# A change to a kernel

A Trainium2 kernel in raw Bass. Each change is traced through the code before it is run; then its result is given, and at the end why.

## The inputs

From the reference program:

~~~python
D_MODEL = 2048
BATCH = 1
SEQ = 256
DEPTH = 2
DEC_BATCH = 8
DEC_SEQ = 1
PAST_LEN = 2048
PAGE_SIZE = 128
RW_HD = 64
RW_W = D_MODEL // 4
RW_HEADS = RW_W // RW_HD
RW_LORA_W = 64
RW_LORA_A = 64
RW_LORA_V = 32
RW_LORA_G = 128
RW_P = 3 * RW_W + RW_LORA_W + RW_LORA_A + RW_LORA_G
RW_GN_EPS = 64e-5
RET_V = 128
RET_QK = 64
RET_W = 3 * D_MODEL // 8
RET_HEADS = RET_W // RET_V
RET_P = 2 * RET_HEADS * RET_QK + 2 * RET_W
ML_V = 128
ML_QK = 64
ML_W = D_MODEL - RW_W - RET_W
ML_HEADS = ML_W // ML_V
ML_P = 2 * ML_HEADS * ML_QK + 2 * ML_W + 2 * ML_HEADS
ML_GATE_CAP = 15.0
MIX_W = RW_W + RET_W + ML_W
P_TOTAL = RW_P + RET_P + ML_P
D_FF = ((8 * D_MODEL + 3 * 256 - 1) // (3 * 256)) * 256
CHUNK = 128
ROPE_BASE = 10000.0
LN_EPS = 1e-5
NORM_EPS = 1e-6
ALPHA = (2 * DEPTH) ** 0.25
BETA = (8 * DEPTH) ** -0.25
kernel_name = 'hymba_rwkv7_retnet_mlstm_step'
~~~

The reference program's inputs, by name, type and shape:

~~~text
x_prompt: float32 [1, 256, 2048]
x_sample: float32 [8, 1, 2048]
state_rw_shift: float32 [2, 8, 2048]
state_rw_wkv: float32 [2, 8, 8, 64, 64]
state_ret: float32 [2, 8, 6, 64, 128]
state_ml_c: float32 [2, 8, 6, 64, 128]
state_ml_n: float32 [2, 8, 6, 64]
state_ml_m: float32 [2, 8, 6]
ln0_g: float32 [2048]
ln0_b: float32 [2048]
w_in: float32 [2, 2048, 6412]
rw_mu: float32 [2, 1792]
rw_w0: float32 [2, 512]
rw_w2: float32 [2, 64, 512]
rw_a0: float32 [2, 512]
rw_a2: float32 [2, 64, 512]
rw_g2: float32 [2, 128, 512]
rw_kk: float32 [2, 512]
rw_ka: float32 [2, 512]
rw_rk: float32 [2, 512]
rw_lnx_g: float32 [2, 512]
rw_lnx_b: float32 [2, 512]
rw_v0: float32 [1, 512]
rw_v1: float32 [1, 2048, 32]
rw_vmu: float32 [1, 32]
rw_v2: float32 [1, 32, 512]
ml_ib: float32 [2, 6]
ml_fb: float32 [2, 6]
ml_norm: float32 [2, 768]
w_out: float32 [2, 2048, 2048]
ln1_g: float32 [2, 2048]
ln1_b: float32 [2, 2048]
w_gate: float32 [2, 2048, 5632]
w_up: float32 [2, 2048, 5632]
w_down: float32 [2, 5632, 2048]
ln2_g: float32 [2, 2048]
ln2_b: float32 [2, 2048]
~~~

## The kernel

This version passes the check below. Parts that the changes do not touch are left out, as marked.

~~~python
import numpy as np
import concourse.bass as bass
from concourse import mybir
F32 = mybir.dt.float32
F32R = mybir.dt.float32r
ALU = mybir.AluOpType
ACT = mybir.ActivationFunctionType
AX = mybir.AxisListType
D = 2048
# ... lines 10 to 15 stand in the diff
NCH = SEQ // CH
RW_W, RW_HEADS, RW_HD = 512, 8, 64
RW_BLK = RW_W // 128
RW_P = 3 * RW_W + 64 + 64 + 128
RW_PB = RW_P // 128
AH, AP_, AV = 6, 3, 128
P_TOTAL = 6412
PAST = 2048
D_FF = 5632
FB = D_FF // 128
# ... lines 26 to 29 left out
GC = 512
RING = 4
# ... lines 32 to 40 left out
IN_ORDER = (3, 4, 5, 6, 7, 0, 1, 2, TAIL, 8, 9, 10, 11)
IN_GROUPS = len(IN_ORDER)
OPEN, RET_FILL = 2, 5
RW_FILL = IN_GROUPS - OPEN - RET_FILL
DOWN_SLABS = FB // 2
FF_GROUPS = D_FF // GC
# ... lines 47 to 49 left out
def constants():
# ... lines 51 to 54 left out
    swap = (q == (p ^ 32))
# ... lines 56 to 59 left out
    first = ((p // 2 == q // 2) & (p < q))
# ... lines 61 to 63 left out
    pos = np.concatenate([np.arange(SEQ), np.full(NS, PAST)]).astype(f)
# ... lines 65 to 92 left out
def build(nc, a, o):
    mm, tr = nc.tensor.matmul, nc.tensor.transpose
    ds = bass.ds
    here = [-(-nc.sbuf_base // 32) * 32]
    def put(name, shape, dt=F32):
        n = int(np.prod(shape[1:])) * 4
# ... lines 99 to 106 stand in the diff
    vfirst = put("v_first", [128, RW_BLK, T])
    prm2 = put("params", [128, 2, 128])
    prm0 = put("params_ln0", [128, 32])
# ... lines 110 to 116 left out
    eps = put("eps", [128, 4])
# ... lines 118 to 120 left out
    ident, halves, swap, ones = (base[:, i, :] for i in range(4))
    arena = here[0]
    def at(name, off, shape, dt=F32):
        assert arena + off + int(np.prod(shape[1:])) * 4 <= nc.sbuf_usable_end, name
        return nc.alloc_sbuf_tensor_at(name, shape, dt, offset=arena + off)
    BLK, BLW = T * 4, TW * 4
    O_H, O_L = 0, KB * BLK
    P_RET = 2 * KB * BLK
    P_RW = P_RET + 18 * BLW
# ... lines 130 to 134 left out
    oh = at("o_hi", O_H, [128, KB, T], F32R)
    ol = at("o_lo", O_L, [128, KB, T], F32R)
    pret = at("p_ret", P_RET, [128, 18, T])
    px = at("p_rw", P_RW, [128, RW_PB, TW])
# ... lines 139 to 147 left out
    hh = at("h_hi", 0, [128, FB, T], F32R)
    hl = at("h_lo", FB * BLK, [128, FB, T], F32R)
    R = at("resid", 2 * FB * BLK, [128, KB, T])
    sg = at("sig_gate", (2 * FB + KB) * BLK, [128, 4, T])
    gu = at("gate_up", (2 * FB + KB + 4) * BLK, [128, 4, T])
    SQ = at("ln_squares", 0, [128, KB, T])
    R1 = [at(f"resid1_{q}", P_RET + KB * BLK + 4 * BLK * q, [128, 4, T]) for q in range(4)]
    small = [P_END]
    def little(name, shape, dt=F32):
        t = at(name, small[0], shape, dt)
        small[0] += -(-int(np.prod(shape[1:])) * 4 // 32) * 32
        return t
    ln_s = little("ln_sum", [128, T])
    ln_m = little("ln_stat", [128, T])
# ... lines 162 to 171 left out
    enam = little("rw_enamid", [128, 4, NCH])
    eend = little("rw_eend", [128, 4, NCH])
    mlb2 = little("ml_bias_scaled", [AH, 2])
# ... lines 175 to 180 stand in the diff
    zst = at("rw_state", Z + 8192 + 6144, [128, 4, 64])
    tm = at("rw_t", P_I, [128, RW_HEADS, CH])
# ... lines 183 to 230 left out
    ps = nc.alloc_psum_tensor("psum", [128, 8, 512], F32)
# ... lines 232 to 237 left out
    S = Names()
    raw_loaded = [nc.alloc_semaphore(f"raw_loaded{i}") for i in range(RING)]
    tail_loaded = [nc.alloc_semaphore(f"tail_loaded{i}") for i in range(RING)]
    class Own:
        def __init__(self, eng, sem):
            self.eng, self.sem, self.n = eng, sem, 0
        def __call__(self, ins):
            self.n += 1
            ins.then_inc(self.sem, 1)
            self.eng.wait_ge(self.sem, self.n)
    def cols(l, name, n):
        return prm2[:, l % 2, PRM_AT[name]:PRM_AT[name] + n]
    def col(l, name, i):
        return prm2[:, l % 2, PRM_AT[name] + i:PRM_AT[name] + i + 1]
# ... lines 252 to 257 stand in the diff
    def mb(r, b, c):
        return px[r, b, c] if b < RW_PB else mx[r, b - RW_PB, c]
    def over(ap, n):
        return ap.unsqueeze(2).to_broadcast([ap.shape[0], ap.shape[1], n])
    def each(ap, m):
        return ap.unsqueeze(1).to_broadcast([ap.shape[0], m, ap.shape[1]])
# ... lines 264 to 273 left out
    def slab0(l, part):
        n = l * LAYER_SLABS
        for name, slabs in (('in', IN_GROUPS * 8), ('out', 32), ('up', 16 * FF_GROUPS),
                            ('down', 4 * DOWN_SLABS)):
            if name == part:
                return n
            n += slabs
    def group0(l, part):
        n = 1 + l * LAYER_GROUPS
        for name, groups in (('in', OPEN), ('out', 4), ('up', 2 * FF_GROUPS), ('down', 4)):
            if name == part:
                return n
            n += groups
# ... lines 287 to 291 left out
        before = l * sum(width(p) - 1 for p in range(OPEN, IN_GROUPS + 4)) + sum(width(p) - 1 for p in range(OPEN, pos))
        return before + n + 1
    def plan(steps, tiles):
        at_, out = 0, {}
        for name, n in steps:
            at_ = min(at_ + n, tiles)
# ... lines 298 to 300 left out
    def slab_of(pos, slabs, tile):
        slab = 0
        while tile >= 2 * slabs * width(pos):
            tile, slab, pos = tile - 2 * slabs * width(pos), slab + slabs, pos + 1
        return slab + tile // (2 * width(pos))
    def chunk_steps(c, tok):
# ... lines 307 to 313 stand in the diff
        [('in', 0), ('a', 7), ('g', 7), ('kk', 11), ('kks', 9), ('bonus', 15)] +
        chunk_steps(0, 34) + chunk_steps(1, 10) + rw_last,
# ... lines 316 to 319 left out
    OUT_A = 20
    RET_POS, RW_POS, OUT_POS = OPEN, OPEN + RET_FILL, IN_GROUPS
# ... lines 322 to 326 left out
    class Parts:
        def __init__(self, plan_, one, pos, slabs=GROUP_SLABS):
            self.i, self.one, self.goals, before = 0, one, {}, 0
            at_ = lambda tile: slab_of(pos, slabs, tile)
# ... lines 331 to 348 left out
    with block:
        @block.sync
        def _(sp):
# ... lines 352 to 359 left out
            for l in range(DEPTH):
# ... lines 361 to 367 left out
                for i in range(8 * IN_GROUPS):
                    s, group, k = slab0(l, 'in') + i, IN_ORDER[i // 8], 2 * (i % 8)
                    if group == TAIL:
# ... lines 371 to 373 left out
                        sp.dma_start(rj[:, :, 288:294], win[:, k:k + 2, c0 + 262:c0 + 268]).then_inc(tail_loaded[s % RING], 16)
                        if l:
# ... lines 376 to 383 stand in the diff
                        sp.dma_start(lora[0:64, 0, :], a['rw_w2'][l]).then_inc(S.lora_loaded, 16)
                        sp.dma_start(lora[64:128, 0, :], a['rw_a2'][l]).then_inc(S.lora_loaded, 16)
# ... lines 386 to 407 left out
                    first = 96 if l else 88
# ... lines 409 to 438 left out
                for j in range(16):
# ... lines 440 to 449 left out
                    if l + 1 < DEPTH and j > 8:
                        for name, n in PRM[2 * (j - 9):2 * (j - 8)]:
                            src = a[name][l if name == 'rw_v0' else l + 1].rearrange("(b c) -> b c", c=128)
# ... lines 453 to 467 left out
            sp.wait_ge(S.shift_stored, 32 * DEPTH)
            sp.wait_ge(S.rw_stored, 16 * 5 * DEPTH)
            sp.wait_ge(S.ret_stored, 16 * 4 * DEPTH)
# ... lines 471 to 478 stand in the diff
                    setat = 4 * ((j // ((last_k + 1) // 2)) % 2)
                if ready is not None:
                    pe.wait_ge(S.x_ready, ready + (k0 // 4 + 2 if k0 else 1))
                for k in (k0, k0 + 1):
                    for n in range(blocks):
                        w0 = wh[:, j % RING, k - k0, 128 * n:128 * n + 128]
                        w1 = wl[:, j % RING, k - k0, 128 * n:128 * n + 128]
                        out = ps[:, setat + n, 0:nt]
                        mm(out, w1, bh[:, k, 0:nt], start=(k == 0), stop=False)
                        mm(out, w0, bl[:, k, 0:nt], start=False, stop=False)
                        last = mm(out, w0, bh[:, k, 0:nt], start=False, stop=(k == last_k))
                last.then_inc(S.slab_used, 1)
            def groups(s0, g0, bodies, kblocks, bh, bl, nt, ready=None, hidden=None):
                slabs = kblocks // 2
                with pe.Fori(0, bodies) as it:
                    for j in range(2 * slabs):
                        if hidden and j == slabs - 2:
                            pe.wait_ge(S.hidden_ready, hidden)
                        product(it * (2 * slabs) + (s0 + j), j, it * 2 + (g0 + j // slabs), 2 * (j % slabs),
                                kblocks - 1, bh, bl, nt, ready=ready if j < slabs else None)
            def kblock(s, half, k, bank0, bh, bl, first, last_k, blocks=4, nt=T):
                if not half:
                    pe.wait_ge(S.lo_ready, s + 1)
                for n in range(blocks):
                    w0 = wh[:, s % RING, half, 128 * n:128 * n + 128]
                    w1 = wl[:, s % RING, half, 128 * n:128 * n + 128]
                    out = ps[:, bank0 + n, 0:nt]
                    mm(out, w1, bh[:, k, 0:nt], start=(k == first), stop=False)
                    mm(out, w0, bl[:, k, 0:nt], start=False, stop=False)
                    last = mm(out, w0, bh[:, k, 0:nt], start=False, stop=(k == last_k))
                if half:
                    last.then_inc(S.slab_used, 1)
# ... lines 511 to 516 left out
            def slab_tiles(l, pos, s, k, bh, bl, nt, opens, closes):
                pe.wait_ge(S.lo_ready, s + 1)
                for n in range(width(pos)):
# ... lines 520 to 525 left out
                    if n == width(pos) - 1:
                        last.then_inc(S.slab_used, 1)
# ... lines 528 to 530 left out
            def in_tiles(l, pos0, groups):
                for pos in range(pos0, pos0 + groups):
                    if pos == RET_POS:
# ... lines 534 to 539 stand in the diff
                for g in range(4):
                    for j, k in enumerate((4, 6, 8, 0, 2)):
# ... lines 542 to 551 left out
            def to_rows(src, n, w, bank0, sem):
# ... lines 553 to 555 left out
            def turn_layer(l, bank, c0):
# ... lines 557 to 559 left out
                pe.wait_ge(S.shift_loaded, 16 * (l + 1))
                for b in range(KB):
# ... lines 562 to 567 stand in the diff
                if first:
                    turn_layer(0, 2, 0)
                for q in range(4):
                    pe.wait_ge(S.ln_squared, 4 * n + q + 1)
                    for b in range(4 * q, 4 * q + 4):
                        last = mm(ps[:, 1, 0:T], ones, SQ[:, b, :], start=(b == 0), stop=(b == KB - 1))
                last.then_inc(S.ln_sumsq_all, 1)
# ... lines 575 to 591 left out
            def attention(l, ml, n, bg):
                src = pml if ml else pret
# ... lines 594 to 686 left out
                for h in range(4, AH):
                    last = mm(ps[:, h, 0:T], sel[0:AH, h, :], ln_s[0:AH, :], start=True, stop=True)
                last.then_inc(S.a_spread, 1)
                bg.to('end')
# ... lines 691 to 698 stand in the diff
                pe.wait_ge(S.shift_cols, l + 1)
                to_rows(lambda b: rows9[:, b, :], KB, 1 + NS, 4, S.shift_turned)
                bg.to('swap')
# ... lines 702 to 750 left out
                for c in range(NCH):
# ... lines 752 to 761 left out
                    for q in range(2):
# ... lines 763 to 765 left out
                        for what, lhs0 in ((0, 18), (1, 4)):
                            if q:
                                pe.wait_ge(S.rw_pairs_taken, 4 * n + 1 + what)
                            for e in range(4):
# ... lines 770 to 772 left out
                                at_ = 256 * (e // 2)
# ... lines 774 to 894 left out
                last.then_inc(S.m_spread, 1)
                attention(l, True, 2 * l + 1, bg)
# ... lines 897 to 910 stand in the diff
                    if l + 1 < DEPTH and j == 11:
                        pe.wait_ge(S.evacuated, g + 1)
# ... lines 913 to 920 stand in the diff
            to_rows(lambda b: R[:, b, SEQ:T], KB, NS, 0, S.y_turned)
        @block.scalar
        def _(act):
            own = Own(act, S.act_steps)
            A = nc.scalar.activation
            def hi4(s0):
                for j in range(RING):
                    act.wait_ge(raw_loaded[j], s0 * 4 + 16)
                    if not (isinstance(s0, int) and s0 < RING):
                        act.wait_ge(S.slab_used, s0 + (j - RING + 1))
                    A(wh[:, j, :, :], raw[:, j, :, :], ACT.Copy).then_inc(S.hi_ready, 1)
            def his(s0, n):
                with act.Fori(0, n // RING) as it:
                    hi4(it * RING + s0)
            def hi1(s, turn=None):
                if turn is not None:
                    act.wait_ge(tail_loaded[s % RING], turn)
                act.wait_ge(raw_loaded[s % RING], 16 * (s // RING + 1))
                act.wait_ge(S.slab_used, s - RING + 1)
                A(wh[:, s % RING, :, :], raw[:, s % RING, :, :], ACT.Copy).then_inc(S.hi_ready, 1)
            def hi_in(l, i):
                turn = i // 4 - 2 * IN_ORDER.index(TAIL) if i < 8 * IN_GROUPS and IN_ORDER[i // 8] == TAIL else None
                if turn is not None:
                    turn = 16 * (turn + 1) if l == 0 else 32 + 64 * (l - 1) + 32 * (turn + 1)
                hi1(slab0(l, 'in') + i, turn)
            def behind(l, pos, plan_):
                def one(i):
                    at_, group = pos + i // 8, IN_ORDER[pos + i // 8]
# ... lines 949 to 977 left out
            def norm_parts(n, gam_, bet_, last=False, ahead=None):
                for q in range(4):
                    qs_, Rq = slice(4 * q, 4 * q + 4), quarter(n, q)
                    act.wait_ge(S.ln_centered, 4 * n + q + 1)
                    A(SQ[:, qs_, :], Rq, ACT.Square).then_inc(S.ln_squared, 1)
                act.wait_ge(S.ln_sumsq_all, n + 1)
                A(ln_m[:, :], ps[:, 1, 0:T], ACT.Sqrt, bias=eps[:, 0:1], scale=1.0 / D).then_inc(S.ln_std, 1)
                for i, (b0, b1) in enumerate(PIECES):
                    act.wait_ge(S.ln_scaled, 5 * n + i + 1)
                    Rp = piece(n, i)
                    for b in range(b1 - b0):
                        ins = A(Rp[:, b, :], Rp[:, b, :], ACT.Identity, scale=gam_(b0 + b), bias=bet_(b0 + b))
                    if last:
                        ins.then_inc(S.x_ready, 1)
                    else:
                        own(ins)
                        A(xh[:, b0:b1, 0:T], Rp, ACT.Copy).then_inc(S.x_hi_ready, 1)
# ... lines 995 to 1000 stand in the diff
                    act.wait_ge(S.a_turned, 2 * n + c + 1)
                    A(ktok[:, c, :], ps[:, 4, 0:384], ACT.Copy)
                    A(vtok[:, c, 0:512], ps[:, 5, :], ACT.Copy)
                    A(vtok[:, c, 512:768], ps[:, 6, 0:256], ACT.Copy).then_inc(S.a_tok, 1)
                for name in ('score', 'num0', 'num1', 'vt'):
# ... lines 1006 to 1011 stand in the diff
                if ml:
                    A(sq[:, :, :], ay[:, :, :], ACT.Square).then_inc(S.a_squares, 1)
                    own(A(mdn[:, :], ps[0:AH, 6, 0:T], ACT.Abs))
                    act.sem_inc(S.m_absden, 1)
                    act.wait_ge(S.m_guarded, l + 1)
                    A(mdn[:, :], mdn[:, :], ACT.Square, scale=float(np.sqrt(NORM_EPS))).then_inc(S.m_eps, 1)
                    act.wait_ge(S.m_var, l + 1)
                    A(ln_s[0:AH, :], mdn[:, :], ACT.Sqrt).then_inc(S.a_std, 1)
                else:
                    A(sq[:, :, :], ay[:, :, :], ACT.Square).then_inc(S.a_squares, 1)
# ... lines 1022 to 1035 left out
                A(oh[:, a0:a0 + AH, :], ay[:, :, :], ACT.Copy).then_inc(S.a_out_hi, 1)
                bg.to('end')
            for name, n in PRM[:-1]:
                src = a[name][0].rearrange("(b c) -> b c", c=128)
                act.dma_start(prm_rows[0][PRM_AT[name]:PRM_AT[name] + n, :], src).then_inc(S.prm_loaded, 16)
            act.dma_start(shift_toks[0][:, :], a['state_rw_shift'][0]).then_inc(S.shift_loaded, 16)
            for q in (1, 3):
                act.wait_ge(S.x_turned, q + 1)
                A(R[:, 4 * q:4 * q + 4, :], ps[:, 4:8, 0:T], ACT.Copy).then_inc(S.x_taken_odd, 1)
# ... lines 1045 to 1056 stand in the diff
                A(shift_out[:, :].rearrange("p (a b) -> p a b", a=4), ps[0:1 + NS, 4:8, :], ACT.Copy).then_inc(S.shift_rows, 1)
                for name in ('swap', 'swap1'):
# ... lines 1059 to 1135 left out
                A(ln_s[0:RW_HEADS, :], ps[0:RW_HEADS, 4, 0:T], ACT.Sqrt, bias=eps[0:RW_HEADS, 2:3],
                  scale=1.0 / RW_HD).then_inc(S.rw_gn_std, 1)
# ... lines 1138 to 1153 left out
                A(men[:, :], rows[:, 2, :], ACT.Exp, scale=-1.0).then_inc(S.m_rows_e, 1)
                act.wait_ge(S.m_exp_in, l + 1)
                for h in range(AH):
                    for c in range(NCH):
# ... lines 1158 to 1180 stand in the diff
            act.wait_ge(S.y_turned, 3)
            A(y_tok[0:NS, 2, :].rearrange("p (a b) -> p a b", a=4), ps[0:NS, 0:4, :], ACT.Copy).then_inc(S.y_rows, 1)
        @block.vector
        def _(dve):
            v = nc.vector
            own = Own(dve, S.dve_steps)
            TT, TS, STT = v.tensor_tensor, v.tensor_scalar, v.scalar_tensor_tensor
# ... lines 1188 to 1193 stand in the diff
                for j in slots:
                    dve.wait_ge(S.hi_ready, s0 + (j + 1))
                    TT(wl[:, j, :, :], raw[:, j, :, :], wh[:, j, :, :].bitcast(F32), ALU.subtract).then_inc(S.lo_ready, 1)
            def lo1(s):
                dve.wait_ge(S.hi_ready, s + 1)
                TT(wl[:, s % RING, :, :], raw[:, s % RING, :, :], wh[:, s % RING, :, :].bitcast(F32),
                   ALU.subtract).then_inc(S.lo_ready, 1)
            def out_part(l, i):
                s0, g0 = slab0(l, 'out'), group0(l, 'out')
                if i < OUT_A and i % 5 == 4:
                    q = i // 5
                    qs_ = slice(4 * q, 4 * q + 4)
                    for n in range(4):
                        if n < 3:
                            dve.wait_ge(S.bank_done, finished(l, IN_GROUPS + q, n))
                        else:
                            dve.wait_ge(S.slab_used, s0 + i + 1)
                        STT(R1[q][:, n, :], xh[:, 4 * q + n, 0:T].bitcast(F32), ALPHA, ps[:, n, 0:T],
                            ALU.mult, ALU.add).then_inc(S.bank_free, 1)
                    dve.wait_ge(S.bank_free, freed(l, IN_GROUPS + q))
                    own(STT(R1[q][:, :, :], xl[:, qs_, 0:T].bitcast(F32), ALPHA, R1[q][:, :, :], ALU.mult, ALU.add))
# ... lines 1215 to 1221 stand in the diff
                        own(TT(gu[:, :, :], R1[0][:, :, :], R1[1][:, :, :], ALU.add))
# ... lines 1223 to 1228 stand in the diff
                    own(TT(d[:, :, 1:SEQ], p[:, :, 0:SEQ - 1], p[:, :, 1:SEQ], ALU.subtract))
                if i == 1:
                    own(TS(d[:, :, 0:1], p[:, :, 0:1], -1.0, None, ALU.mult))
                if i == 2:
                    own(TT(d[:, :, SEQ:T], p[:, :, T:TW], p[:, :, SEQ:T], ALU.subtract))
                if i == 3:
                    own(TT(d, d, over(cols(l, 'rw_mu', RW_PB)[:, b0:b0 + n], T), ALU.mult))
                if i == 4:
                    own(TT(p[:, :, 0:T], p[:, :, 0:T], d, ALU.add))
# ... lines 1238 to 1243 stand in the diff
                        mix(l, 0, 4, i - r0)
                    lo1(slab0(l, 'in') + 8 * OPEN + RING + i)
                return Parts(ret_plan, one, RET_POS)
# ... lines 1247 to 1263 left out
            def norm(n, last=False, first=None, ahead=None):
# ... lines 1265 to 1267 left out
                for q in range(4):
                    Rq = quarter(n, q)
# ... lines 1270 to 1274 left out
                dve.wait_ge(S.ln_std, n + 1)
                own(v.reciprocal(ln_m[:, :], ln_m[:, :]))
                dve.wait_ge(S.ln_centered, 4 * n + 4)
                def scale(i):
                    Rp = piece(n, i)
# ... lines 1280 to 1286 stand in the diff
                for i in range(5):
                    if not last:
                        low(i)
# ... lines 1290 to 1294 left out
            def attention(l, ml, n, bg):
# ... lines 1296 to 1298 left out
                src = pml if ml else pret
# ... lines 1300 to 1337 left out
                for p in range(AP_):
                    bg.to(f'v{p}')
                    dve.wait_ge(S.a_vspread, n * AP_ + p + 1)
                    b0 = 4 if ml or p != 1 else 6
# ... lines 1342 to 1393 left out
            own(TT(gu[:, :, :], gu[:, :, :], R[:, 12:16, :], ALU.add))
            dve.wait_ge(S.prm0_turned, 1)
# ... lines 1396 to 1407 stand in the diff
                            if g == 0:
                                v.tensor_copy(px[:, 12:14, :], ps[:, 0:2, 0:TW])
                                v.tensor_copy(pret[:, 0:2, :], ps[:, 2:4, 0:T]).then_inc(S.evacuated, 1)
                            else:
                                v.tensor_copy(pret[:, 2:6, :], ps[:, 4:8, 0:T]).then_inc(S.evacuated, 1)
# ... lines 1413 to 1422 stand in the diff
                dve.wait_ge(S.rdec_loaded, 32 * (l + 1))
                TT(kw[:, :, SEQ:T], pret[:, 0:AP_, SEQ:T], pret[:, 0:AP_, SEQ:T], ALU.add).then_inc(S.ret_in, 1)
                bg.to('swap')
                dve.wait_ge(S.ret_swapped, 2 * l + 1)
                TT(rtmp[:, 0:4, :], ps[:, 4:8, 0:T], each(rrot[:, 1, :], 4), ALU.mult).then_inc(S.ret_swap_taken, 1)
# ... lines 1428 to 1652 left out
                TT(mnq[:, :, :], qs[:, :, CH:SEQ], over(mnc[:, 0, :], CH), ALU.mult).then_inc(S.m_nq, 1)
                then(TT(mnt[:, :], mnc[:, 0, :], mdc[:, :], ALU.mult))
# ... lines 1655 to 1664 stand in the diff
                    lo4(s + 4)
                    lo4(s + 8)
                    dve.wait_ge(S.gate_sig, it + (l * FF_GROUPS + 1))
                    TT(gu[:, :, :], sg[:, :, :], ps[:, 0:4, 0:T], ALU.mult).then_inc(S.evacuated, 1)
                    dve.wait_ge(S.evacuated, it * 2 + (group0(l, 'up') + 1))
                    dve.sem_inc(S.gated, 1)
# ... lines 1671 to 1674 left out
                    dve.wait_ge(S.slab_used, s + 16)
                    TT(gu[:, :, :], gu[:, :, :], ps[:, 4:8, 0:T], ALU.mult).then_inc(S.evacuated, 1)
                    dve.wait_ge(S.evacuated, it * 2 + (group0(l, 'up') + 2))
# ... lines 1678 to 1693 stand in the diff
                    residual_group(s + 2 * DOWN_SLABS, blk + 4, 4, g + 2)
                    if more:
# ... lines 1696 to 1705 stand in the diff
          'ln1_g', 'ln1_b', 'w_gate', 'w_up', 'w_down', 'ln2_g', 'ln2_b']
_OUTS = [('y_prompt', (1, SEQ, D)), ('y_sample', (NS, 1, D)),
# ... lines 1708 to 1726 left out
~~~

## The check

Each version is built for the chip and then run in the instruction-level simulator with its race detector on. The run must end, and the outputs must be finite and agree with the reference within bounds. A version can fail by a data race, a semaphore race, a deadlock, NaN or inf, wrong values, a read of memory that it has not written, or a refusal by the build. The simulator fills memory that was never written with NaN and refuses most reads of bytes that still belong to an earlier tile. The race detector takes semaphore waits and drains, with what follows from them, as order. Queue order serves between TensorE's matmuls and transposes, except in the row-tile case below; on another engine it does not order a compute instruction's write after an earlier compute instruction's read, whatever the distance. It also counts as data races, when nothing orders them, two engines on one PSUM bank and 32-partition quadrant, reads included; two matmuls from different row tiles of one tiling mode into one bank and quadrant; and two Pool instructions in which different Q7 cores both read or both write the same 16 partitions, the cores being counted from each operand's start partition. A wait on an engine's compute instruction covers its earlier compute instructions. Most reads of SBUF or PSUM bytes last written under another tensor's name are refused, padding included.

## Change 1, to the kernel above

~~~diff
--- before.py
+++ after.py
@@ -10,6 +10,7 @@
 SEQ, NS = 256, 8
 T = SEQ + NS
 TW = T + NS
+TX = TW + 2
 DEPTH = 2
 KB = D // 128
 CH = 128
@@ -99,8 +100,8 @@
         t = nc.alloc_sbuf_tensor_at(name, shape, dt, offset=here[0])
         here[0] += -(-n // 32) * 32
         return t
-    xh = put("x_hi", [128, KB, TW], F32R)
-    xl = put("x_lo", [128, KB, TW], F32R)
+    xh = put("x_hi", [128, KB, TX], F32R)
+    xl = put("x_lo", [128, KB, TX], F32R)
     raw = put("w_raw", [128, RING, 2, GC])
     wh = put("w_hi", [128, RING, 2, GC], F32R)
     wl = put("w_lo", [128, RING, 2, GC], F32R)
@@ -175,6 +176,7 @@
     mfin = little("m_final", [AH, NS + 1])
     mcol = little("m_carried", [AH, 1])
     mst = little("m_state", [AH, NS])
+    gwb = little("ln_columns", [128, 4, 2])
     rows9 = at("shift_cols", O_L + 4 * BLK, [128, KB, 1 + NS])
     mq = at("rw_mq", Z, [128, RW_HEADS, 2, CH])
     tok = at("rw_tok", Z + 8192, [128, 3, RW_W])
@@ -252,6 +254,10 @@
     def quarter(n, q):
         return R1[q][:, :, :] if n % 2 else R[:, 4 * q:4 * q + 4, :]
     PIECES = ((0, 2), (2, 4), (4, 8), (8, 12), (12, 16))
+    def ready0(n):
+        return 5 * n + 4 * min(max(n - 1, 0), 2 * DEPTH - 1)
+    def hi_ready0(n):
+        return 5 * n + 4 * min(max(n - 1, 0), 2 * DEPTH - 1)
     def piece(n, i):
         b0, b1 = PIECES[i]
         return quarter(n, b0 // 4)[:, b0 % 4:b0 % 4 + b1 - b0, :]
@@ -307,7 +313,7 @@
         levels = [(f'{what}{c}.{lev}', n if lev else 6) for lev in range(6) for what, n in (('x', 2), ('y', 3))]
         return [(f'tok{c}', tok), (f'pairs{c}', 5), (f'more{c}', 6), (f'l{c}', 4)] + levels + \
                [(f'w{c}', 3), (f'u{c}', 3), (f'out{c}', 3)]
-    ret_steps = [('shift', 5), ('swap', 6), ('swap1', 5), ('turn0', 116), ('turn1', 5), ('score', 5), ('num0', 4), ('num1', 5),
+    ret_steps = [('shift', 30), ('swap', 6), ('swap1', 5), ('turn0', 91), ('turn1', 5), ('score', 5), ('num0', 4), ('num1', 5),
                  ('vt', 14), ('v0', 8), ('v1', 4), ('v2', 4), ('sy', 4), ('sumsq', 6), ('spread', 9), ('spread1', 5)]
     rw_last = [('sa', 25), ('sv', 7), ('sy', 16), ('gn', 4), ('gnss', 7), ('gnsp', 8)]
     rw_steps = [
@@ -376,8 +382,8 @@
                             sp.dma_start(rj[:, :, 320:352], v1[:, k:k + 2, :]).then_inc(tail_loaded[s % RING], 16)
                     else:
                         load(s, s, win, k, GC * group)
-                    if i == 7:
-                        sp.wait_ge(S.x_ready, 10 * l + 5)
+                    if i == 12:
+                        sp.wait_ge(S.ln_sumsq_all, 2 * l + 1)
                         sp.dma_start(rrot[:, :, :].rearrange("p a b -> p (a b)"), a['c_rot']).then_inc(S.rdec_loaded, 16)
                         sp.dma_start(rdec[:, :, :].rearrange("p a b -> p (a b)"), a['c_ret']).then_inc(S.rdec_loaded, 16)
                     if i == 9:
@@ -471,8 +477,10 @@
             sp.wait_ge(S.ml_stored, 16 * 10 * DEPTH)
         @block.tensor
         def _(pe):
-            def product(s, j, g, k0, last_k, bh, bl, nt, blocks=4, ready=None, setat=None):
+            def product(s, j, g, k0, last_k, bh, bl, nt, blocks=4, ready=None, setat=None, plain=None):
                 pe.wait_ge(S.lo_ready, s + 1)
+                if plain is not None:
+                    pe.wait_ge(S.x_ready, plain + k0 // 4 + 1)
                 if k0 == 0 and g is not None:
                     pe.wait_ge(S.evacuated, g - 1)
                 if setat is None:
@@ -534,6 +542,8 @@
                         pe.wait_ge(S.evacuated, group0(l, 'in') + 1)
                     nt = TW if IN_ORDER[pos] in (0, 1, 2, 3, TAIL) else T
                     for j in range(GROUP_SLABS):
+                        if l and pos == RET_POS:
+                            pe.wait_ge(S.x_ready, ready0(2 * l) + 4 + (j // 2 + 2 if j else 1))
                         yield from slab_tiles(l, pos, slab0(l, 'in') + 8 * pos + j, 2 * j, xh, xl, nt, j == 0, j == 7)
             def out_tiles(l):
                 pe.wait_ge(S.a_done, 2 * l + 1)
@@ -562,6 +572,20 @@
                     last = tr(ps[:, bank + 1, c0 + 8 * b:c0 + 8 * b + 8], shift_toks[l][:, 128 * b:128 * b + 128],
                               ident[0:NS, 0:NS])
                 last.then_inc(S.layer_turned, 1)
+            def early(n, s, g, nt):
+                for j in range(16):
+                    if j == 8:
+                        pe.wait_ge(S.ln_std, n + 1)
+                    product(s + j, j, g + j // 8, 2 * (j % 8), KB - 1, xh, xl, nt, plain=None if j // 8 else ready0(n))
+                    if j == 1:
+                        pe.wait_ge(S.ln_sum, n + 1)
+                        mm(ps[:, 4, 0:T], ones, ln_s[:, :], start=True, stop=True).then_inc(S.ln_sum_all, 1)
+                    if j == 5:
+                        for q in range(4):
+                            pe.wait_ge(S.ln_squared, 4 * n + q + 1)
+                            for b in range(4 * q, 4 * q + 4):
+                                last = mm(ps[:, 5, 0:T], ones, SQ[:, b, :], start=(b == 0), stop=(b == KB - 1))
+                        last.then_inc(S.ln_sumsq_all, 1)
             def norm_sums(n, first=False):
                 pe.wait_ge(S.ln_sum, n + 1)
                 mm(ps[:, 0, 0:T], ones, ln_s[:, :], start=True, stop=True).then_inc(S.ln_sum_all, 1)
@@ -691,8 +715,11 @@
             for l in range(DEPTH):
                 pe.wait_ge(S.layer_taken, l + 1)
                 s, g = slab0(l, 'in'), group0(l, 'in')
-                for j in range(8 * OPEN):
-                    product(s + j, j, g + j // 8, 2 * (j % 8), KB - 1, xh, xl, T if j // 8 else TW, ready=None if j // 8 else 10 * l)
+                if l:
+                    early(2 * l, s, g, TX)
+                else:
+                    for j in range(8 * OPEN):
+                        product(s + j, j, g + j // 8, 2 * (j % 8), KB - 1, xh, xl, T if j // 8 else TW, ready=None if j // 8 else 0)
                 bg = Behind(in_tiles(l, RET_POS, RET_FILL), ret_plan)
                 bg.to('shift')
                 pe.wait_ge(S.evacuated, g + OPEN)
@@ -897,14 +924,14 @@
                 pe.wait_ge(S.a_done, 2 * l + 2)
                 for g in range(4):
                     s = slab0(l, 'out') + OUT_A + 3 * g
-                    if g == 1:
+                    if g == 0:
                         pe.wait_ge(S.bank_free, freed(l, IN_GROUPS + 3))
                     if g > 1:
                         pe.wait_ge(S.evacuated, group0(l, 'out') + g - 1)
                     for i in range(6):
-                        kblock(s + i // 2, i % 2, 10 + i, 4 * ((g + 1) % 2), oh, ol, 10, KB - 1)
-                norm_sums(2 * l + 1)
-                groups(slab0(l, 'up'), group0(l, 'up'), FF_GROUPS - 1, KB, xh, xl, T, ready=10 * l + 5)
+                        kblock(s + i // 2, i % 2, 10 + i, 4 * (g % 2), oh, ol, 10, KB - 1)
+                early(2 * l + 1, slab0(l, 'up'), group0(l, 'up'), T + 2)
+                groups(slab0(l, 'up') + 16, group0(l, 'up') + 2, FF_GROUPS - 2, KB, xh, xl, T, ready=ready0(2 * l + 1) + 4)
                 s, g = slab0(l, 'up') + 16 * (FF_GROUPS - 1), group0(l, 'up') + 2 * (FF_GROUPS - 1)
                 for j in range(16):
                     product(s + j, j, g + j // 8, 2 * (j % 8), KB - 1, xh, xl, T)
@@ -913,8 +940,9 @@
                         turn_layer(l + 1, 0, 0)
                 pe.wait_ge(S.hidden_ready, FF_GROUPS * (l + 1) - 1)
                 groups(slab0(l, 'down'), group0(l, 'down'), 2, FB, hh, hl, T, hidden=FF_GROUPS * (l + 1))
-                norm_sums(2 * l + 2)
-            pe.wait_ge(S.x_ready, 10 * DEPTH + 5)
+                if l + 1 == DEPTH:
+                    norm_sums(2 * l + 2)
+            pe.wait_ge(S.x_ready, ready0(2 * DEPTH + 1))
             to_rows(lambda b: R[:, b, 0:128], KB, 128, 0, S.y_turned)
             to_rows(lambda b: R[:, b, 128:256], KB, 128, 4, S.y_turned)
             pe.wait_ge(S.y_rows, 1)
@@ -995,6 +1023,54 @@
                     if ahead is not None and i == 3:
                         hi_in(ahead, RING)
                         hi_in(ahead, RING + 1)
+            def plain_high(n, q, gam_, g):
+                act.wait_ge(S.evacuated, g + q + 1)
+                for b in range(4):
+                    last = A(xh[:, 4 * q + b, 0:T], quarter(n, q)[:, b, :], ACT.Identity, scale=gam_(4 * q + b), bias=eps[:, 3:4])
+                last.then_inc(S.x_hi_ready, 1)
+            def early(n, s, gam_, bet_, ffn=None):
+                def squares(q):
+                    act.wait_ge(S.ln_centered, 4 * n + q + 1)
+                    A(SQ[:, 4 * q:4 * q + 4, :], quarter(n, q), ACT.Square).then_inc(S.ln_squared, 1)
+                def normal(i):
+                    b0, b1 = PIECES[i]
+                    act.wait_ge(S.slab_used, s + 8 + b1 // 2)
+                    act.wait_ge(S.ln_scaled, 5 * n + i + 1)
+                    Rp = piece(n, i)
+                    for b in range(b1 - b0):
+                        ins = A(Rp[:, b, :], Rp[:, b, :], ACT.Identity, scale=gam_(b0 + b), bias=bet_(b0 + b))
+                    own(ins)
+                    A(xh[:, b0:b1, 0:T], Rp, ACT.Copy).then_inc(S.x_hi_ready, 1)
+                hi1(s + 4)
+                hi1(s + 5)
+                squares(0)
+                squares(1)
+                hi1(s + 6)
+                squares(2)
+                squares(3)
+                for j in (7, 8, 9):
+                    hi1(s + j)
+                act.wait_ge(S.ln_sumsq_all, n + 1)
+                A(ln_m[:, :], ps[:, 5, 0:T], ACT.Sqrt, bias=eps[:, 0:1], scale=1.0 / D).then_inc(S.ln_std, 1)
+                for j in (10, 11, 12):
+                    hi1(s + j)
+                normal(0)
+                hi1(s + 13)
+                normal(1)
+                if ffn is not None:
+                    act.wait_ge(S.gated, ffn * (FF_GROUPS + 1) + 2)
+                    for b in range(4):
+                        last = A(sg[:, b, :], gu[:, b, :], ACT.Sigmoid, bias=gwb[:, b, 1:2], scale=-1.0)
+                    last.then_inc(S.gate_sig, 1)
+                hi1(s + 14)
+                hi1(s + 15)
+                normal(2)
+                hi1(s + 16)
+                hi1(s + 17)
+                normal(3)
+                hi1(s + 18)
+                hi1(s + 19)
+                normal(4)
             def attention(l, ml, n, bg):
                 for c in range(NCH):
                     bg.to(f'turn{c}')
@@ -1006,6 +1082,10 @@
                     bg.to(name)
                 act.wait_ge(S.a_kv_turned, n + 1)
                 A(kst[:, :, :].rearrange("p a k -> p (a k)"), ps[0:AH * NS, 4, 0:128 * AP_], ACT.Copy).then_inc(S.a_kv_ready, 1)
+                if not ml:
+                    act.wait_ge(S.rw_mix, l + 1)
+                    A(px[0:64, 12, 0:T], px[0:64, 12, 0:T], ACT.Tanh)
+                    A(px[:, 13, 0:T], px[:, 13, 0:T], ACT.Sigmoid).then_inc(S.rw_in, 1)
                 for name in tuple(f'v{p}' for p in range(AP_)) + ('sy', 'sumsq'):
                     bg.to(name)
                 act.wait_ge(S.a_y_ready, n + 1)
@@ -1045,12 +1125,12 @@
             hi4(0)
             norm_parts(0, lambda b: prm0[:, b:b + 1], lambda b: prm0[:, 16 + b:17 + b], ahead=0)
             for l in range(DEPTH):
-                hi_in(l, RING + 2)
-                hi_in(l, RING + 3)
-                his(slab0(l, 'in') + 2 * RING, 8 * OPEN - RING)
-                act.wait_ge(S.rw_mix, l + 1)
-                A(px[0:64, 12, 0:T], px[0:64, 12, 0:T], ACT.Tanh)
-                A(px[:, 13, 0:T], px[:, 13, 0:T], ACT.Sigmoid).then_inc(S.rw_in, 1)
+                if l:
+                    early(2 * l, slab0(l, 'in'), lambda b: col(l - 1, 'ln2_g', b), lambda b: col(l - 1, 'ln2_b', b))
+                else:
+                    hi_in(l, RING + 2)
+                    hi_in(l, RING + 3)
+                    his(slab0(l, 'in') + 2 * RING, 8 * OPEN - RING)
                 bg = behind(l, RET_POS, ret_plan)
                 bg.to('shift')
                 act.wait_ge(S.shift_turned, l + 1)
@@ -1158,23 +1238,30 @@
                         last = A(ssb[:, c, h, :], ssb[:, c, h, :], ACT.Exp, bias=mct[:, c, h:h + 1])
                 last.then_inc(S.m_exp, 1)
                 attention(l, True, 2 * l + 1, bg)
-                his(slab0(l, 'out') + OUT_A + 4, 12)
-                norm_parts(2 * l + 1, lambda b: col(l, 'ln1_g', b), lambda b: col(l, 'ln1_b', b))
+                for q in range(4):
+                    for j in range(3):
+                        hi1(slab0(l, 'out') + OUT_A + RING + 3 * q + j)
+                    plain_high(2 * l + 1, q, lambda b: col(l, 'ln1_g', b), group0(l, 'out'))
+                early(2 * l + 1, slab0(l, 'up'), lambda b: col(l, 'ln1_g', b), lambda b: col(l, 'ln1_b', b), ffn=l)
                 act.wait_ge(S.ml_stored, 160 * (l + 1))
-                with act.Fori(0, FF_GROUPS) as it:
+                with act.Fori(1, FF_GROUPS) as it:
                     s = it * 16 + (slab0(l, 'up') + 4)
                     hi4(s)
                     hi4(s + 4)
                     act.wait_ge(S.slab_used, s + 4)
-                    act.wait_ge(S.gated, it + (l * FF_GROUPS + 1))
+                    act.wait_ge(S.gated, it + (l * (FF_GROUPS + 1) + 2))
                     A(sg[:, :, :], ps[:, 0:4, 0:T], ACT.Sigmoid).then_inc(S.gate_sig, 1)
                     hi4(s + 8)
                     hi4(s + 12)
-                his(slab0(l, 'down') + 4, 4 * DOWN_SLABS - RING)
                 if l + 1 < DEPTH:
-                    hi4(slab0(l + 1, 'in'))
-                norm_parts(2 * l + 2, lambda b: col(l, 'ln2_g', b), lambda b: col(l, 'ln2_b', b), last=l + 1 == DEPTH,
-                           ahead=l + 1 if l + 1 < DEPTH else None)
+                    for q, (j, m) in enumerate(((4, 24), (28, 24), (52, 20), (72, 16))):
+                        his(slab0(l, 'down') + j, m)
+                        if q == 3:
+                            hi4(slab0(l + 1, 'in'))
+                        plain_high(2 * l + 2, q, lambda b: col(l, 'ln2_g', b), group0(l, 'down'))
+                else:
+                    his(slab0(l, 'down') + 4, 4 * DOWN_SLABS - RING)
+                    norm_parts(2 * l + 2, lambda b: col(l, 'ln2_g', b), lambda b: col(l, 'ln2_b', b), last=True)
             for t in range(2):
                 act.wait_ge(S.y_turned, t + 1)
                 A(y_tok[:, t, :].rearrange("p (a b) -> p a b", a=4), ps[:, 4 * t:4 * t + 4, :], ACT.Copy).then_inc(S.y_rows, 1)
@@ -1188,6 +1275,7 @@
             own(v.memset(eps[:, 0:1], LN_EPS))
             own(v.memset(eps[:, 1:2], NORM_EPS))
             own(v.memset(eps[:, 2:3], GN_EPS))
+            own(v.memset(eps[:, 3:4], 0.0))
             dve.sem_inc(S.evacuated, 1)
             dve.sem_inc(S.gated, 1)
             def lo4(s0, slots=range(RING)):
@@ -1215,7 +1303,7 @@
                 if i >= OUT_A and (i - OUT_A) % 3 == 2:
                     q = (i - OUT_A) // 3
                     dve.wait_ge(S.slab_used, s0 + i + 1)
-                    b0 = 4 * ((q + 1) % 2)
+                    b0 = 4 * (q % 2)
                     TT(R1[q][:, :, :], R1[q][:, :, :], ps[:, b0:b0 + 4, 0:T], ALU.add).then_inc(S.evacuated, 1)
                     dve.wait_ge(S.evacuated, g0 + q + 1)
                     if q == 1:
@@ -1223,6 +1311,75 @@
                     if q > 1:
                         own(TT(gu[:, :, :], gu[:, :, :], R1[q][:, :, :], ALU.add))
                 lo1(s0 + RING + i)
+                if i > OUT_A and (i - OUT_A) % 3 == 0:
+                    plain_low(2 * l + 1, (i - OUT_A) // 3 - 1, lambda b: col(l, 'ln1_g', b))
+            def columns(src, at_):
+                src = src.rearrange("p (c k) -> p k c", c=2)
+                own(v.tensor_copy(xh[:, :, at_:at_ + 2], src))
+                own(TT(xl[:, :, at_:at_ + 2], src, xh[:, :, at_:at_ + 2].bitcast(F32), ALU.subtract))
+            def plain_low(n, q, gam_):
+                dve.wait_ge(S.x_hi_ready, hi_ready0(n) + q + 1)
+                for b in range(4):
+                    last = STT(xl[:, 4 * q + b, 0:T], quarter(n, q)[:, b, :], gam_(4 * q + b), xh[:, 4 * q + b, 0:T].bitcast(F32),
+                               ALU.mult, ALU.subtract)
+                last.then_inc(S.x_ready, 1)
+            def unmix(s, b0, g, z, more=None):
+                dve.wait_ge(S.slab_used, s)
+                at_ = TW if more is not None else T
+                own(v.tensor_copy(gwb[:, :, :], ps[:, b0:b0 + 4, at_:at_ + 2]))
+                if more is not None:
+                    more()
+                for b in range(4):
+                    last = STT(z[:, b, :], ln_s[:, :], gwb[:, b, 0:1], ps[:, b0 + b, 0:T], ALU.mult, ALU.subtract)
+                last.then_inc(S.evacuated, 1)
+                dve.wait_ge(S.evacuated, g)
+            def early(n, s, gam_, first, second, third):
+                v.tensor_reduce(ln_s[:, :], gu[:, :, :].rearrange("p b t -> p t b"), AX.X, ALU.add).then_inc(S.ln_sum, 1)
+                plain_low(n, 3, gam_)
+                lo1(s + 4)
+                dve.wait_ge(S.ln_sum_all, n + 1)
+                own(TS(ln_s[:, :], ps[:, 4, 0:T], 1.0 / D, None, ALU.mult))
+                for q in range(4):
+                    Rq = quarter(n, q)
+                    TT(Rq, Rq, each(ln_s[:, :], 4), ALU.subtract).then_inc(S.ln_centered, 1)
+                    if q == 1:
+                        lo1(s + 5)
+                for j in (6, 7, 8):
+                    lo1(s + j)
+                dve.wait_ge(S.ln_std, n + 1)
+                own(v.reciprocal(ln_m[:, :], ln_m[:, :]))
+                dve.wait_ge(S.ln_centered, 4 * n + 4)
+                def scale(i):
+                    Rp = piece(n, i)
+                    TT(Rp, Rp, each(ln_m[:, :], Rp.shape[1]), ALU.mult).then_inc(S.ln_scaled, 1)
+                def low(i):
+                    b0, b1 = PIECES[i]
+                    dve.wait_ge(S.x_hi_ready, hi_ready0(n) + 4 + i + 1)
+                    TT(xl[:, b0:b1, 0:T], piece(n, i), xh[:, b0:b1, 0:T].bitcast(F32), ALU.subtract).then_inc(S.x_ready, 1)
+                lo1(s + 9)
+                scale(0)
+                scale(1)
+                lo1(s + 10)
+                first()
+                lo1(s + 11)
+                lo1(s + 12)
+                scale(2)
+                low(0)
+                lo1(s + 13)
+                low(1)
+                second()
+                scale(3)
+                lo1(s + 14)
+                lo1(s + 15)
+                scale(4)
+                low(2)
+                lo1(s + 16)
+                lo1(s + 17)
+                low(3)
+                lo1(s + 18)
+                lo1(s + 19)
+                third()
+                low(4)
             def mix(l, b0, n, i):
                 p, d = px[:, b0:b0 + n, :], diff[:, 0:n, :]
                 if i == 0:
@@ -1238,6 +1395,10 @@
             def behind_ret(l):
                 r0 = 8 * IN_ORDER.index(0) - 8 * OPEN + 9
                 def one(i):
+                    if i < 5:
+                        mix(l, 12, 2, i)
+                    if i == 5:
+                        dve.sem_inc(S.rw_mix, 1)
                     if i == r0:
                         dve.wait_ge(S.bank_free, freed(l, IN_ORDER.index(0)))
                     if r0 <= i < r0 + 5:
@@ -1280,7 +1441,7 @@
                     TT(Rp, Rp, each(ln_m[:, :], Rp.shape[1]), ALU.mult).then_inc(S.ln_scaled, 1)
                 def low(i):
                     b0, b1 = PIECES[i]
-                    dve.wait_ge(S.x_hi_ready, 5 * n + i + 1)
+                    dve.wait_ge(S.x_hi_ready, hi_ready0(n) + i + 1)
                     TT(xl[:, b0:b1, 0:T], piece(n, i), xh[:, b0:b1, 0:T].bitcast(F32), ALU.subtract).then_inc(S.x_ready, 1)
                 for i in range(3):
                     scale(i)
@@ -1396,12 +1557,29 @@
             own(v.tensor_copy(prm0[:, :], ps[:, 4, 0:32]))
             norm(0, first=0, ahead=RING)
             for l in range(DEPTH):
-                dve.wait_ge(S.x_ready, 10 * l + 5)
+                s0, g0 = slab0(l, 'in'), group0(l, 'in')
+                if l:
+                    def open_a():
+                        def past():
+                            v.tensor_copy(px[:, 12:14, T:TW], ps[:, 0:2, T:TW])
+                        unmix(s0 + 8, 0, g0 + 1, sg, past)
+                        own(TT(sg[:, :, :], sg[:, :, :], each(ln_m[:, :], 4), ALU.mult))
+                        for b in range(4):
+                            dst = px[:, 12 + b, 0:T] if b < 2 else pret[:, b - 2, :]
+                            last = TS(dst, sg[:, b, :], -1.0, gwb[:, b, 1:2], ALU.mult, ALU.add)
+                        own(last)
+                    def open_b():
+                        unmix(s0 + 16, 4, g0 + 2, sg, lambda: None)
+                        own(TT(sg[:, :, :], sg[:, :, :], each(ln_m[:, :], 4), ALU.mult))
+                        for b in range(4):
+                            last = TS(pret[:, 2 + b, :], sg[:, b, :], -1.0, gwb[:, b, 1:2], ALU.mult, ALU.add)
+                        own(last)
+                    early(2 * l, s0, lambda b: col(l - 1, 'ln2_g', b), open_a, lambda: None, open_b)
+                dve.wait_ge(S.x_ready, ready0(2 * l + 1))
                 TT(rows9[:, :, :], xh[:, :, SEQ - 1:T].bitcast(F32), xl[:, :, SEQ - 1:T].bitcast(F32), ALU.add).then_inc(S.shift_cols, 1)
                 dve.wait_ge(S.layer_taken, l + 1)
                 own(TS(ka1[:, :], cols(l, 'rw_ka', 4), -1.0, 1.0, ALU.mult, ALU.add))
-                s0, g0 = slab0(l, 'in'), group0(l, 'in')
-                for g in range(OPEN):
+                for g in range(OPEN if l == 0 else 0):
                     for i in range(8):
                         if i == 7:
                             dve.wait_ge(S.slab_used, s0 + 8 * g + 8)
@@ -1413,10 +1591,6 @@
                             dve.wait_ge(S.evacuated, g0 + g + 1)
                         if g or i > 1:
                             lo1(s0 + 8 * g + RING + i)
-                        if g and i < 5:
-                            mix(l, 12, 2, i)
-                        if g and i == 5:
-                            dve.sem_inc(S.rw_mix, 1)
                 bg = behind_ret(l)
                 then = (lambda ins: (own(ins), bg.step()))
                 bg.to('shift')
@@ -1655,10 +1829,29 @@
                 then(TT(mnc[:, 1, :], mnc[:, 1, :], mnt[:, :], ALU.add))
                 attention(l, True, 2 * l + 1, bg)
                 dve.wait_ge(S.a_done, 2 * l + 2)
+                columns(cols(l, 'ln1_g', 2 * KB), T)
                 for i in range(OUT_A, 32):
                     out_part(l, i)
-                norm(2 * l + 1)
-                dve.wait_ge(S.x_ready, 10 * l + 10)
+                s1, g1 = slab0(l, 'up'), group0(l, 'up')
+                def gate_a():
+                    unmix(s1 + 8, 0, g1 + 1, gu)
+                    TT(gu[:, :, :], gu[:, :, :], each(ln_m[:, :], 4), ALU.mult).then_inc(S.gated, 1)
+                def gate_b():
+                    dve.wait_ge(S.gate_sig, l * FF_GROUPS + 1)
+                    for b in range(4):
+                        last = STT(gu[:, b, :], gu[:, b, :], gwb[:, b, 1:2], sg[:, b, :], ALU.subtract, ALU.mult)
+                    own(last)
+                def up_a():
+                    unmix(s1 + 16, 4, g1 + 2, sg)
+                    own(TT(sg[:, :, :], sg[:, :, :], each(ln_m[:, :], 4), ALU.mult))
+                    for b in range(4):
+                        last = STT(gu[:, b, :], sg[:, b, :], gwb[:, b, 1:2], gu[:, b, :], ALU.subtract, ALU.mult)
+                    own(last)
+                    dve.sem_inc(S.gated, 1)
+                    v.tensor_copy(hh[:, 0:4, :], gu[:, :, :]).then_inc(S.hidden_hi, 1)
+                    dve.wait_ge(S.hidden_hi, l * FF_GROUPS + 1)
+                    TT(hl[:, 0:4, :], gu[:, :, :], hh[:, 0:4, :].bitcast(F32), ALU.subtract).then_inc(S.hidden_ready, 1)
+                early(2 * l + 1, s1, lambda b: col(l, 'ln1_g', b), gate_a, gate_b, up_a)
                 dve.wait_ge(S.ml_stored, 160 * (l + 1))
                 def hidden(it, turn=False):
                     s = it * 16 + slab0(l, 'up')
@@ -1678,16 +1871,23 @@
                     v.tensor_copy(hh[:, ds(it * 4, 4), :], gu[:, :, :]).then_inc(S.hidden_hi, 1)
                     dve.wait_ge(S.hidden_hi, it + (l * FF_GROUPS + 1))
                     TT(hl[:, ds(it * 4, 4), :], gu[:, :, :], hh[:, ds(it * 4, 4), :].bitcast(F32), ALU.subtract).then_inc(S.hidden_ready, 1)
-                with dve.Fori(0, FF_GROUPS - 1) as it:
+                with dve.Fori(1, FF_GROUPS - 1) as it:
                     hidden(it)
                 hidden(FF_GROUPS - 1, l + 1 < DEPTH)
+                def plain(q):
+                    if l + 1 < DEPTH:
+                        plain_low(2 * l + 2, q, lambda b: col(l, 'ln2_g', b))
                 def down(s, blk, g, more):
                     for k in range(4, 24, 4):
                         lo4(s + k)
+                        if blk and k == 12:
+                            plain(1)
                     residual_x(blk)
                     residual_group(s + DOWN_SLABS, blk, 0, g + 1)
                     for k in range(24, 44, 4):
                         lo4(s + k)
+                        if k == 32:
+                            plain(blk // 4)
                     residual_x(blk + 4)
                     if more:
                         lo4(s + 44, range(3))
@@ -1696,10 +1896,13 @@
                         lo4(s + 44, (3,))
                 g = group0(l, 'down')
                 dve.wait_ge(S.hidden_ready, FF_GROUPS * (l + 1))
+                if l + 1 < DEPTH:
+                    columns(cols(l, 'ln2_g', 2 * KB), TW)
                 own(v.memset(gu[:, :, :], 0.0))
                 down(slab0(l, 'down'), 0, g, True)
                 down(slab0(l, 'down') + 2 * DOWN_SLABS, 8, g + 2, l + 1 < DEPTH)
-                norm(2 * l + 2, last=l + 1 == DEPTH, ahead=slab0(l + 1, 'in') + RING if l + 1 < DEPTH else None)
+                if l + 1 == DEPTH:
+                    norm(2 * l + 2, last=True)
 _NAMES = ['x_prompt', 'x_sample', 'state_rw_shift', 'state_rw_wkv', 'state_ret', 'state_ml_c', 'state_ml_n', 'state_ml_m',
           'ln0_g', 'ln0_b', 'w_in', 'rw_mu', 'rw_w0', 'rw_w2', 'rw_a0', 'rw_a2', 'rw_g2', 'rw_kk', 'rw_ka', 'rw_rk',
           'rw_lnx_g', 'rw_lnx_b', 'rw_v0', 'rw_v1', 'rw_vmu', 'rw_v2', 'ml_ib', 'ml_fb', 'ml_norm', 'w_out',
~~~

### Trace

1. Hunks in order.
 - `TX = TW + 2` = 274; `xh`, `xl` widen from 272 to 274 columns; new little `gwb` [128,4,2]; new counters `ready0`, `hi_ready0`.
 - `ret_steps`: 'shift' 5 to 30, 'turn0' 116 to 91.
 - SP: the rrot/rdec load moves from i == 7 (wait `x_ready`) to i == 12 (wait `ln_sumsq_all`).
 - PE: `product` gains `plain`; `in_tiles` waits on `x_ready`; `early` puts the sums in banks 4 and 5; out banks swap; `norm_sums` stays for n = 0 and 4.
 - ACT: `plain_high`, `early`; Tanh/Sigmoid of px 12:14 move into the retention attention; gate loop starts at 1.
 - DVE: eps column 3, out banks, `columns`, `plain_low`, `unmix`, `early`, mix moved to `behind_ret`, `hidden` from 1, `plain` inside `down`.

2. Space and shape. Each of xh and xl grows 16*2*4 = 128 bytes, gwb takes 32: 288 bytes in all. The total cannot be formed. A 274-column output is 1096 bytes, inside one 2 KiB bank. `gwb` is written by `tensor_copy` in `unmix` before use, and eps column 3 by the new memset.

3. Algebra. With m in `ln_s` and r in `ln_m`, the matmul gives (gR)W, and the two extra columns give gW and bW. `unmix` forms m*gW - (gR)W. Times r that is -(y - bW). `open_a` and `open_b` take -1 times it plus `gwb[:, b, 1:2]`, which is y. The gate uses `scale=-1.0`, bias bW: sigmoid(y). `gate_b` gives (gu - bW)*sg = -gate*sig, and `up_a` multiplies by (sg - bW) = -up. The signs cancel. `columns` reads 2*KB parameters from 'ln1_g' or 'ln2_g' and splits them as (c k); it needs the bias stored next to the gain. The PRM order is left out.

4. Counters. `x_ready` and `x_hi_ready` grow 5 for n = 0 and 9 for each of n = 1, 2, 3: bases 0, 5, 14, 23, 32. The formula gives 5+0, 10+4, 15+8, 20+12. The end is 37, and `ready0(5)` = 25+12 = 37. `rows9` waits `ready0(3)` = 23 in layer 1, after both passes. `gated`: 1 at start, two in `early`, ten from `hidden` for it = 1..10, so 12 a layer; ACT waits 2, then it + 2 (3 for it = 1, after `up_a`), and 14 in layer 1. `gate_sig`, `hidden_hi` and `hidden_ready` stay at 11. All agree.

5. Do plain and normalised x collide in xh? Slabs s..s+15 read plain x. `normal(i)` waits `s + 8 + b1 // 2`: for (0,2) that is s+9, the second group's slab 8 done; for (12,16), s+16. `low(i)` follows `x_hi_ready`, which carries that wait. The next group needs `ready0 + 4` plus the piece. Residual reads by DVE precede `plain_high`, which waits `evacuated g + q + 1`; `plain_low` then follows `x_hi_ready`. For down, `residual_x(blk)` stands before the residual group of its quarter; its body is left out. Closed on the printed order.

6. PSUM. Out now uses `4 * (g % 2)` on both PE and DVE: banks 0-3, 4-7, 0-3, 4-7. The `bank_free` wait moves to g == 0 with banks 0-3. Up group 0 takes banks 0-3 with `evacuated g - 1`, which means out group 2 is evacuated. Bank 4 at j == 1 follows `ln_sum`, issued after out group 3 was evacuated. DVE reads bank 4 before centring; ACT reads bank 5 before `ln_std`. Group 1 enters banks 4-7 after `ln_std`, so both reads are over. `unmix` reads banks 0-3 while PE is in 4-7. No two engines share a bank.

7. Deadlock in `early`? `hi1(s+5)` needs slab_used s+2, which PE reaches before squares. `lo1(s+5)` comes after the second centring, so PE reaches j == 5 and waits for squares that ACT runs with `hi1(s+6)` at slab_used s+3. `hi1(s+9)` needs s+6, reached at j == 5. After `ln_std`, `hi1(s+12)` needs s+9: slab 8 has been lowered and `evacuated` is at g. `first()` needs s+8, lowered already. Sigmoid waits `gated` from `first()`. `hi1(s+17)` needs s+14: `lo1(s+13)` precedes `second()`. `hi1(s+19)` needs s+16: `lo1(s+15)` precedes `low(2)`. `third()` needs s+16. No cycle.

8. Down in layer 0. ACT blocks are 4..27, 28..51, 52..71, 72..87, 88 in all. `hi` of 27 needs 24 slabs used; DVE has lowered 23 by `lo4(s+20)`, and group 0 ends at 22. `plain(1)` comes after 56..59, with ACT past `plain_high(1)`. For group 2, `hi` of 71 needs 68; slabs up to 67 are lowered. Then the next layer's first four, and `plain_high(3)`. The counts close.

9. The moved mix. Thirty 'shift' tiles are 3.75 slabs of 8 tiles, inside s+16..s+19, which `early` lowers. k up to 7 needs `low(2)`. Then DVE's lo of slabs s+20..s+22 needs slab_used up to s+19, which three finished slabs give. i == 5 is reached well inside 'turn0' (132 tiles in all), so ACT's `rw_mix` wait after `a_kv_turned` is met. px T:TW is written by `past()` and covered by `own(last)`.

10. Arena, FFN side. BLK = 1056. hh 0:4 is bytes 0-4223, where SQ was read out before j == 6. hl 0:4 is 46464-50687; R1 starts at 50688. They abut, so `low(4)` after `up_a` still reads intact R1. In layer 1, pret from 33792 and px blocks 12:14 at 66432-68607 lie under hh/hl, whose matmuls are finished, and below R at 92928.

11. Does `early` write sg before stores are done? The sigmoid now precedes `act.wait_ge(S.ml_stored, ...)`, where earlier every sg write followed it. sg covers 109824-114047. gu, R1 and SQ were already written ahead of that wait. Whether a stored state tile lies under sg stands in left-out lines, so this stays an open risk.

12. SP at i == 9 loads `lora`; the old wait at i == 7 came before it, the new one at i == 12 after. The rrot wait now covers the SQ reads, not the later accesses to R or the sg scratch of `open_a`. Places of lora, rrot and rdec are left out. The new choice fits buffers over SQ for rrot and elsewhere for lora. Loading at i == 12 blocks nothing: `ln_sumsq_all` (3 in layer 1) comes at j == 5 and needs no slab past s+9.

13. Legality. Each STT has one PSUM tensor input, and the scalars are [P,1] in SBUF. ACT scale and bias pointers are [P,1]. The Trainium skill's VectorE page warns that a same-engine read-after-write needs a semaphore; `own` or `evacuated` stands between each pair.

14. Weighing: counters, banks, order and algebra close on printed lines, the PRM order and the body of `residual_x` apart. Remaining risks are unseen overlaps (sg against ML stores, lora or rrot against SQ, R or sg), which would appear as a data race. The riskiest new access is ACT overwriting plain xh, closed by `act.wait_ge(S.slab_used, s + 8 + b1 // 2)`. The forecast is a pass, with a data race as the main alternative.

Verdict before the run: it passes the check (chance of passing: 62 in 100).

### Result

The version passed the check.

## Why change 1 passed

A near version failed with a data race:

~~~text
PsumBankConflict: PSUM bank conflict (core 0): DVE READ(psum) and the earlier PE WRITE(psum) both use PSUM bank 4, partitions 0-31, and nothing orders them: the earlier instruction is PE instruction #4002 and engine DVE is only synchronized with PE instructions through #3999.
Prior Instruction I-6619 :  PE Matmult out=[dt.float32@psum_set+2048:[[4096, 128], [1, 264]]] in=[dt.float32r@o_hi_64_set+2640:[[4224, 128], [1, 264]], dt.float32r@w_hi_52_set+3072:[[4096, 128], [1, 128]]] start_tensor_calc=False stop_tensor_calc=False tile_size=(128, 128) tile_position=(0, 0) 
[cut]
~~~

From that version to this one:

~~~diff
--- before.py
+++ after.py
@@ -1304,5 +1304,5 @@
                     q = (i - OUT_A) // 3
                     dve.wait_ge(S.slab_used, s0 + i + 1)
-                    b0 = 4 * ((q + 1) % 2)
+                    b0 = 4 * (q % 2)
                     TT(R1[q][:, :, :], R1[q][:, :, :], ps[:, b0:b0 + 4, 0:T], ALU.add).then_inc(S.evacuated, 1)
                     dve.wait_ge(S.evacuated, g0 + q + 1)
~~~

The change swaps the PSUM banks of the last out product: `kblock` now gets `4 * (g % 2)`, so groups 0 to 3 use banks 0-3, 4-7, 0-3, 4-7. The DVE evacuation must swap too, and `b0 = 4 * (q % 2)` does it. At q = 0, DVE waits for `slab_used` of `s0 + 23` and reads banks 0-3. PE, already on group 1, writes banks 4-7. Reuse of banks 0-3 by group 2 waits for `evacuated` at `group0(l, 'out') + 1`.

The near version kept `4 * ((q + 1) % 2)` on DVE. At q = 0 it read banks 4-7 while PE, with no wait at g = 1 beyond `kblock`'s `lo_ready`, was filling them. The message fits: offset 2048 is bank 4, `o_hi` offset 2640 is block 10, and `w_hi` offset 3072 is ring slot 3, the slot of slab `s0 + 23`, group 1's first. Its write is #4002; DVE's wait covers #3999 (likely the last matmul of slab `s0 + 22`). Before the change both sides used `(g + 1) % 2`, so they agreed.

The rule, in the check and the message, is that two engines may not use one bank and 32-partition quadrant unordered. The Trainium skill's PSUM page gives the same rule for the chip. That the near version would also read wrong sums is not run.

The trace in hindsight. The forecast was right. Step 6 decided it: it sets the PE and DVE banks of the out groups side by side and finds 0-3, 4-7, 0-3, 4-7 on both, the agreement that the near version lacks.

Step 8 has a false count, "88 in all": its four ACT blocks hold 24 + 24 + 20 + 16 = 84 slabs; the 88 includes slabs 0 to 3, raised in the last gate trip. Nothing rested on it.

Step 13 is too broad twice. Only the STT in `unmix` has a PSUM tensor input; those in `plain_low`, `gate_b` and `up_a` read SBUF alone, so "at most one" is what holds. Nor does `own` or `evacuated` stand between every pair: the centred residual is read after `ln_centered`, `gate_a`'s `gu` after `gate_sig`, and `hh` after `hidden_hi`. Each of these is a semaphore wait, so the conclusion stands.

Steps 5, 11 and 12 leaned on left-out lines: the body of `residual_x`, and the places of stored tiles, `lora`, `rrot` and `rdec`. Step 12's buffer layout was a guess. The pass settles in the simulator that no race was flagged there. Step 3's parameter order is likewise borne out by the values.

To carry over. When a change swaps the PSUM banks of alternating groups, work out the bank expression of the writer and of the evacuating reader for the first groups, and check which bank the writer fills next at the moment the reader's wait is met.
